# A change to a kernel

A Trainium2 kernel in Tile. Each change is traced through the code before it is run; then its result is given, and at the end why.

## The inputs

From the reference program:

~~~python
D_MODEL = 1024
BATCH = 1
SEQ = 512
DEPTH = 2
N_MIXERS = 3
POOL_WINDOWS = (2, 4, 8, 16)
POOL_GROUPS = len(POOL_WINDOWS)
POOL_GROUP_DIM = D_MODEL // POOL_GROUPS
SGU_CHUNK = 128
SGU_WIDTH = D_MODEL
SGU_HEAD_DIM = 128
SGU_HEADS = SGU_WIDTH // SGU_HEAD_DIM
MLA_HEADS = 16
MLA_Q_LORA = 256
MLA_KV_LORA = 128
MLA_NOPE = 128
MLA_ROPE = 64
MLA_V = 128
ROPE_THETA = 10000.0
Q_BLOCK = 128
D_FF = 4 * D_MODEL
RMS_EPS = 1e-6
LN_EPS = 1e-5
MAX_POS_OFFSET = 4096
N_POOL_LAYERS = len(range(0, DEPTH, N_MIXERS))
N_SGU_LAYERS = len(range(1, DEPTH, N_MIXERS))
N_MLA_LAYERS = len(range(2, DEPTH, N_MIXERS))
DEPTH_2 = 1
HEAD_DIM = 64
D_ATTN = D_MODEL // 2
D_RWKV = D_MODEL - D_ATTN
N_Q_HEADS = D_ATTN // HEAD_DIM
N_KV_HEADS = max(1, N_Q_HEADS // 4)
Q_PER_KV = N_Q_HEADS // N_KV_HEADS
D_KV = N_KV_HEADS * HEAD_DIM
WINDOW = 128
BLOCK = 128
N_BUCKETS = 32
MAX_DISTANCE = 128
N_RWKV_HEADS = D_RWKV // HEAD_DIM
LORA_DECAY = 64
LORA_ICLR = 64
LORA_GATE = 128
def setup_inputs(seed=0):
    out = dict(first_inputs(seed))
    for name, value in second_inputs(seed + 1).items():
        if name != "x":
            out[name + "_2"] = value
    return out
def setup_inputs(seed=0):
    import zlib
    import numpy as np
    out = dict(_drawn_inputs(seed))
    spreads = {}
    factors = {'sgu_ln_g': 2.818,
     'sgu_ln_b': 8.0,
     'norm_mix_post_2': 3.461,
     'norm_ffn_pre_2': 3.413,
     'norm_ffn_post_2': 4.987,
     'sinks_2': 8.0,
     'ln_x_g_2': 4.145,
     'ln_x_b_2': 4.465,
     'conv_b_2': 3.446}
    for name, (base, spread) in spreads.items():
        noise = np.random.default_rng([zlib.crc32(name.encode()), seed]).standard_normal(out[name].shape)
        drawn = base * np.exp(spread * noise) if base else spread * noise
        out[name] = __import__('jax').numpy.asarray(drawn.astype(out[name].dtype))
    for name, factor in factors.items():
        out[name] = (out[name] * factor).astype(out[name].dtype)
    return out
~~~

## The kernel

This version passes the check below. Parts that the changes do not touch are left out, as marked.

~~~python
import math
from contextlib import ExitStack, nullcontext
import concourse.bass as bass
import concourse.tile as tile
from concourse import mybir
F32 = mybir.dt.float32
R32 = mybir.dt.float32r
AF = mybir.ActivationFunctionType
ALU = mybir.AluOpType
AX = mybir.AxisListType
P = 128
T = 512
D = 1024
KD = D // P
HALVES = ((0, T // 2), (T // 2, T))
class Net:
    def __init__(self, tc, ctx, a):
# ... lines 18 to 22 left out
        self.wp = pool("wp", 3)
        self.pool = pool
    def name(self, s):
        self.n += 1
        return f"{s}_{self.n}"
    def psum_pool(self, **tags):
        self.tags = tags
        return self.tc.tile_pool(name=self.name("ps"), bufs=1, space=bass.MemoryType.PSUM)
    def psum(self, tag="mm", bufs=None):
        bufs = self.tags[tag]
        return self.ps.tile([P, T], F32, tag=tag, bufs=bufs, name=self.name("ps"))
    def xs(self, nm):
        return self.xp.tile([P, T], F32, tag="x", bufs=8, name=self.name(nm))
    def split(self, src, hi, lo, eng=None, pin=False):
        self.hi_ins = self.nc.scalar.activation(hi, src, AF.Copy)
        if pin:
            self.tc.keep_in_program_order(self.hi_ins)
        (eng or self.nc.vector).tensor_tensor(out=lo, in0=src, in1=hi.bitcast(F32), op=ALU.subtract)
    def load_w(self, src, a, b, eng=None, pin=False):
        nc = self.nc
        raw = self.wp.tile([P, a, b], F32, tag="raw", bufs=2, name=self.name("raw"))
        nc.sync.dma_start(out=raw, in_=src)
        hi = self.wp.tile([P, a, b], R32, tag="whi", name=self.name("whi"))
# ... lines 46 to 61 stand in the diff
        ins = mm(out, w[0], x[0], start=start, stop=False)
        if pin:
            pin(ins)
        mm(out, w[0], x[1], start=False, stop=False)
        mm(out, w[1], x[0], start=False, stop=stop)
    def by_halves(self, last, then, load=None, n=0, eng=None, at=()):
        units = []
        late = lambda: [load(j, self.nc.gpsimd, j > 1 or eng is not None) for j in range(1, n)]
        r0, r1 = HALVES[0]
        run(last(r0, r1))
        units.append(load(0, eng))
        steps = then(r0, r1)
        free, pin = lambda ins: ins, self.tc.keep_in_program_order
        self.pin_steps = pin if at else free
        if not at:
            run(steps)
            units += late()
        for i, _ in enumerate(last(*HALVES[1], pin if at else None)):
            if i in at:
                next(steps, None)
        if at:
            run(steps)
            units += late()
        self.pin_steps = free
        run(then(*HALVES[1]))
        return units
    def act_pair(self, pool, tag, n=T):
        hi = pool.tile([P, n], R32, tag=tag, name=self.name(tag + "h"))
        lo = pool.tile([P, n], R32, tag=tag, name=self.name(tag + "l"))
        return hi, lo
    def scr(self, n=T, tag="s"):
        return self.sp.tile([P, n], F32, tag=tag, name=self.name(tag))
    def setup(self):
        nc, a, cst = self.nc, self.a, self.cst
        self.ident = cst.tile([P, P], F32, name="ident")
# ... lines 97 to 104 left out
    def load_params(self, rows, key, eng):
        nc = self.nc
        n = sum(ap.shape[0] for _, ap in rows)
        raw = self.sp.tile([P, P], F32, tag="prm", bufs=1, name=f"prm_{key}")
        cols = self.cst.tile([P, n], F32, name=f"pc_{key}")
        at = 0
        where = {}
        for nm, ap in rows:
            eng.dma_start(out=raw[at : at + ap.shape[0], :], in_=ap)
            where[nm] = (at, ap.shape[0])
            at += ap.shape[0]
        ps = self.psum("sm")
        nc.tensor.transpose(ps[:, :n], raw[:n, :], self.ident[:n, :n])
        nc.vector.tensor_copy(cols, ps[:, :n])
        for nm, (o, k) in where.items():
            self.pc[nm] = cols[:, o : o + k]
    def colsum(self, ps, src, r0, r1):
        for b in range(r0 // P, r1 // P):
            self.nc.tensor.matmul(
                ps[:, b : b + 1], src[:, b * P - r0 : (b + 1) * P - r0], self.ones[:, 0:1], start=True, stop=True
# ... lines 125 to 134 left out
        ps = self.psum(tag)
# ... lines 136 to 141 left out
    def sqsum(self, tiles, r0, r1, new=None, eng=None):
        nc = self.nc
        new = new or (lambda: self.scr(r1 - r0))
        acc = new()
        for k, xk in enumerate(tiles):
            dst = acc if k == 0 else new()
# ... lines 148 to 151 left out
    def rms_steps(self, tiles, r0, r1, *how, tag="sm"):
# ... lines 153 to 156 left out
        st = self.psum("ad")
# ... lines 158 to 164 left out
    def ada_load(self, i, col, n, k0, pool, tag, bufs):
        kn = 2048 // n
        raw = pool.tile([P, kn, n], F32, tag=tag, bufs=bufs, name=self.name("ada"))
# ... lines 168 to 170 left out
    def ada_pe(self, ps, part):
        raw, k0, kn, n = part
# ... lines 173 to 175 left out
    def ada_dve(self, acc, part):
        nc = self.nc
        raw, k0, kn, n = part
# ... lines 179 to 186 left out
        ps = self.psum("sm")
        at, todo = 0, []
        for col, n, acc, rows in parts:
# ... lines 190 to 199 left out
    def ada_acc(self, n):
        return self.sp.tile([P, n], F32, tag="adaacc", bufs=3, name=self.name("adaacc"))
    def ada_chunk(self, i, chunk):
        for half in range(2):
# ... lines 204 to 216 left out
    def norm_split1(self, rb, xk, scale, shift, hk, r0=0, r1=T, before=None, last=True):
# ... lines 218 to 224 left out
        hi, lo = hk[0][:, r0:r1], hk[1][:, r0:r1]
# ... lines 226 to 234 left out
    def normer(self, tiles, scale, shift, rms=None):
# ... lines 236 to 246 left out
    def head(self, units, h, after=None):
        pss = [self.psum() for _ in range(2 * len(units))]
        for r0, r1 in HALVES:
# ... lines 250 to 275 left out
    def mlp(self, i, h, g2, extra=iter(()), head=None):
# ... lines 277 to 279 left out
        for g in range(9):
# ... lines 281 to 287 left out
            if pend is not None:
# ... lines 289 to 292 left out
                def put(m, ps, r0, r1):
                    x = self.x[m][:, r0:r1]
                    nc.vector.scalar_tensor_tensor(x, ps[:, 0 : r1 - r0], g2[:, m : m + 1], x, op0=ALU.mult, op1=ALU.add)
# ... lines 296 to 299 left out
    def w2_unit(self, w, g, u, split=True):
# ... lines 301 to 304 left out
    def down(self, pend, put, r0=0, r1=T, pin=None, last=False):
# ... lines 306 to 317 left out
    def first_layer(self):
        nc, a = self.nc, self.a
        with self.tc.tile_pool(name="adp", bufs=1) as adp:
# ... lines 321 to 335 left out
                r = adp.tile([P, T], F32, tag="row", bufs=2, name=self.name("row"))
# ... lines 337 to 343 left out
            rows = [
# ... lines 345 to 351 left out
            xt = [self.wp.tile([P, 2, D], F32, tag=t, bufs=n, name=f"xt{i}") for i, (t, n) in enumerate((("raw", 2), ("raw", 2), ("whi", 3)))]
# ... lines 353 to 362 left out
            xn = [self.wp.tile([P, 2, D], F32, tag="wlo", name=f"xn{i}") for i in range(3)]
# ... lines 364 to 380 left out
            pw = self.wp.tile([P, KD, 256], F32, tag="raw", bufs=2, name="pw")
# ... lines 382 to 397 left out
            pwh = self.wp.tile([P, KD, 256], R32, tag="whi", name="pwh")
            pwl = self.wp.tile([P, KD, 256], R32, tag="wlo", name="pwl")
# ... lines 400 to 427 left out
            w1, pss = [], []
            def part(u):
                if u < 3:
                    w1.append(self.w1_unit(0, u * 256, nc.gpsimd if u < 2 else None))
                cc, ch = 4 * D + u * 256, 3 * D + u * 256
# ... lines 433 to 441 left out
                    r = adp.tile([P, T], F32, tag="row", bufs=2, name=self.name("row"))
# ... lines 443 to 452 left out
            acc, st = self.sqsum(self.x, 0, T), self.psum()
# ... lines 454 to 471 left out
    def load_sgu_spatial(self):
        nc, a = self.nc, self.a
        hi = self.wsp.tile([P, KD, P], R32, name="wshi")
        lo = self.wsp.tile([P, KD, P], R32, name="wslo")
        for q in range(2):
            raw = self.scr().rearrange("p (h s) -> p h s", h=4)
# ... lines 478 to 492 left out
    def sgu_unit(self, q, c, *how):
        src = self.a["sgu_w_in"][0, q * T : (q + 1) * T, c : c + T]
        return self.load_w(src.rearrange("(k p) m -> p k m", p=P), 4, T, *how)
    def sgu(self, h, g1, w):
# ... lines 497 to 499 left out
        st = [self.sp.tile([P, 2, 6], F32, tag="bst", bufs=4, name=f"bst{n}") for n in range(4)]
        mv = self.sp.tile([P, 4, 2], F32, tag="bmv", bufs=1, name="bmv")
        for j in range(2):
# ... lines 503 to 505 left out
            pss = [self.psum() for _ in range(4)]
# ... lines 507 to 518 left out
        nm = self.sp.tile([P, 4], F32, tag="t", bufs=8, name="nm")
# ... lines 520 to 557 left out
        def put(m, ps, r0, r1):
            x = self.x[m][:, r0:r1]
            nc.vector.scalar_tensor_tensor(x, ps[:, 0 : r1 - r0], g1[:, m : m + 1], x, op0=ALU.mult, op1=ALU.add)
        return self.proj_add(a["sgu_w_out"][0], gated, put, SGU_FULL)
    def proj_w(self, w_ap, u):
        return w_ap[:, u * 256 : (u + 1) * 256].rearrange("(k p) m -> p k m", p=P)
    def proj_mm(self, *how, **kw):
        for _ in self.proj_steps(*how, **kw):
            pass
    def proj_steps(self, w, act, pss, r0, r1, k0, k1, pin=None, m0=0):
        for m, ps in enumerate(pss, m0):
# ... lines 569 to 574 left out
    def proj_add(self, w_ap, act, put, full, begun=None):
        load = lambda u: self.load_w(self.proj_w(w_ap, u), KD, 256)
        def unit(u, w, r0, r1, pin=None):
            pss = [self.psum(), self.psum()]
# ... lines 579 to 589 left out
        def rest(r0, r1, pin=None):
            for u, wu in zip(range(full, 4), w):
                if not (begun and wu is begun[0] and r0 == 0):
                    yield from unit(u, wu, r0, r1, pin)
        return rest
    def block2_normer(self):
# ... lines 596 to 602 left out
        def rms(tiles, r0, r1):
# ... lines 604 to 606 left out
            for k, xk in enumerate(tiles):
# ... lines 608 to 615 left out
            st = self.psum("ad")
            for j, ac in enumerate((acc, acf)):
                for b in range(nb):
                    pin(nc.tensor.matmul(
                        st[:, j * nb + b : j * nb + b + 1], ac[:, b * P : (b + 1) * P], self.ones[:, 0:1], start=True, stop=True))
            sm = self.sp.tile([P, 2, nb], F32, tag="m12", bufs=2, name=self.name("m12"))
            nc.vector.tensor_copy(sm.rearrange("p j b -> p (j b)"), st[:, 0 : 2 * nb])
            m2 = self.sp.tile([P, nb], F32, tag="t", bufs=8, name=self.name("m2"))
            nc.vector.scalar_tensor_tensor(m2, sm[:, 0], 1e-6, sm[:, 1], op0=ALU.mult, op1=ALU.add)
            rs2 = self.rstd_from(m2, self.eps12, 1.0 / D, nb)
            m1s.append(sm[:, 0])
# ... lines 627 to 644 left out
        add = None
# ... lines 646 to 650 left out
                pin(add())
            add = lambda x=x, t=t: nc.vector.tensor_tensor(out=x, in0=x, in1=t, op=ALU.add)
        pin(add())
    def as_(self):
        return self.sp.tile([P, T], F32, tag="s", bufs=8, name=self.name("as"))
    def g(self, nm, shape=None):
        return self.mp.tile(shape or [P, T], F32, tag="g", bufs=G_BUFS, name=self.name(nm))
    def ftile(self, src):
        return src
# ... lines 660 to 666 stand in the diff
            self.mc[nm] = t
        self.lw = self.g("lw")
        nc.sync.dma_start(out=self.lw[0:64, :], in_=a["w_decay_up_2"][0])
        nc.sync.dma_start(out=self.lw[64:128, :], in_=a["w_iclr_up_2"][0])
        self.wg = self.mcp.tile([P, T], F32, name="wg")
        nc.sync.dma_start(out=self.wg, in_=a["w_gate_up_2"][0])
        self.oka = self.mcp.tile([P, 4], F32, name="oka")
        nc.vector.tensor_scalar(self.oka, self.pc["k_a"], -1.0, 1.0, op0=ALU.mult, op1=ALU.add)
        self.sinkb = self.mcp.tile([P, 8], F32, name="sinkb")
# ... lines 676 to 684 left out
        ps = self.psum("sm")
# ... lines 686 to 689 left out
        nc.sync.dma_start(out=self.fd, in_=f[0:8, :].unsqueeze(1).to_broadcast([8, P, 384]))
    def proj_tile(self, w, m, h):
        ps = self.psum()
        s = slice(m * P, (m + 1) * P)
# ... lines 694 to 698 left out
    def mixer_tile(self, c, ps):
        nc = self.nc
        t = self.xs(f"p{c}_") if c < 4 else self.g(f"p{c}_")
        if c < 6:
            nc.scalar.copy(t, ps)
# ... lines 704 to 709 left out
    def mixer_first(self, pss):
        nc = self.nc
        self.om = self.mcp.tile([P, 14], F32, name="om")
        nc.vector.tensor_scalar(self.om, self.pc["rwkv_shift_mix"], -1.0, 1.0, op0=ALU.mult, op1=ALU.add)
        self.pt = {}
        for c, ps in zip((18, 19, 10, 11, 6, 7), pss):
# ... lines 716 to 719 left out
    def mixer_proj(self, h, finish):
        nc = self.nc
        pin = self.tc.keep_in_program_order
        def proj(c, w):
            ps = self.psum()
            s = slice(c % 2 * P, (c % 2 + 1) * P)
# ... lines 726 to 731 left out
        nc.gpsimd.memset(self.rst.rearrange("p (c t) -> p c t", t=CH)[:, :, 0:1], 0.0)
# ... lines 733 to 735 left out
        both = lambda gr, f: [f(pr[2 * gr + i]) for i in range(2)]
# ... lines 737 to 782 left out
        t = self.wp.tile([P, 2, 32, 32], F32, tag="whi", bufs=3, name="nt")
# ... lines 784 to 786 left out
        ps = self.psum()
# ... lines 788 to 800 left out
    def small_inverses(self):
# ... lines 802 to 804 left out
        prod = self.wp.tile([P, B * B], F32, tag="wlo", bufs=3, name="prod")
        nc.gpsimd.memset(Tv, 0.0)
        nc.gpsimd.memset(Tv.rearrange("p i c -> p (i c)")[:, 0 : B * B : B + 1], 1.0)
        for j in range(B - 1):
            m, n = B - 1 - j, j + 1
            p3 = prod[:, 0 : m * n].rearrange("p (i c) -> p i c", c=n)
            nc.vector.tensor_tensor(
                out=p3, in0=Tv[:, j, 0:n].unsqueeze(1).to_broadcast([P, m, n]),
                in1=N[:, j, n:B].unsqueeze(2).to_broadcast([P, m, n]), op=ALU.mult)
            nc.vector.tensor_tensor(out=Tv[:, n:B, 0:n], in0=Tv[:, n:B, 0:n], in1=p3, op=ALU.add)
        for h in range(8):
            j, e = h // 2, h % 2
            td = self.td[e]
            dst = bass.AP(td.tensor, td.offset + j * P + e * 64, [[TD_CHUNK // 2, 16], [T, 32], [1, 32]])
            nc.sync.dma_start(out=dst, in_=Tv[16 * h : 16 * h + 16])
    def attn_kv(self):
# ... lines 821 to 823 left out
        for kv in range(2):
            t = self.mcp.tile([P, 2, T], F32, name=f"kz{kv}")
# ... lines 826 to 828 left out
            self.kz.append(t)
        ps = self.psum()
        for n in range(4):
            nc.tensor.transpose(ps[:, n * P : (n + 1) * P], vt[:, n * P : (n + 1) * P], self.ident)
        self.vt = self.g("vt")
        nc.scalar.copy(self.vt, ps)
    def attention(self, hq, n):
        nc = self.nc
        if n == 0:
            self.bias = self.g("bias")
            for e in range(2):
                src = self.fd[2 * hq + e]
                src = bass.AP(src.tensor, src.offset + 127, [[383, P], [1, 256]])
                nc.sync.dma_start(out=self.bias[:, e * 256 : e * 256 + 256], in_=src)
# ... lines 843 to 846 left out
        lo = P if n == 0 else 0
        w = 256 - lo
        b3 = lambda t: t.rearrange("p (e k) -> p e k", e=2)[:, :, lo:256]
        ps = self.psum("at")
# ... lines 851 to 855 left out
        nm = self.sp.tile([P, 2], F32, tag="nm", bufs=3, name=self.name("nm"))
        sm = self.sp.tile([P, 2], F32, tag="sm", bufs=3, name=self.name("sm"))
        nc.vector.tensor_reduce(out=nm, in_=sc[:, :, 0 : w + 1], axis=AX.X, op=ALU.max, negate=True)
        for e in range(2):
            nc.scalar.activation(
                sc[:, e, 0 : w + 1], sc[:, e, 0 : w + 1], AF.Exp, bias=nm[:, e : e + 1], accum_out=sm[:, e : e + 1])
# ... lines 862 to 865 left out
    def attention_out(self, hq, n, sc):
        nc = self.nc
        kv, lo = hq // 2, P if n == 0 else 0
        b3 = lambda t: t.rearrange("p (e k) -> p e k", e=2)[:, :, lo:256]
        tps = self.psum("at")
        for e in range(2):
            for b in range(lo // P, 2):
                nc.tensor.transpose(
                    tps[:, e * 256 + b * P : e * 256 + (b + 1) * P], sc[:, e, b * P - lo : (b + 1) * P - lo], self.ident)
# ... lines 875 to 882 stand in the diff
                    pT[:, e * 256 + b * P : e * 256 + (b + 1) * P], start=b == lo // P, stop=b == 1)
        hi, lo_ = self.mixin[hq]
# ... lines 885 to 1014 stand in the diff
        b3 = lambda t, p=slice(0, P): t[p].unsqueeze(2).to_broadcast([t[p].shape[0], 4, CH])
        m, v = t("om"), t("ov")
        nc.vector.tensor_reduce(out=m, in_=o, axis=AX.X, op=ALU.add)
        nc.vector.scalar_tensor_tensor(o, b3(m), -1.0 / 64, o, op0=ALU.mult, op1=ALU.add)
        sq = self.scr(256).rearrange("p (j m) -> p j m", j=4)
        nc.scalar.activation(sq, o, AF.Square, scale=0.125)
        nc.vector.tensor_reduce(out=v, in_=sq, axis=AX.X, op=ALU.add)
        rs = t("ors")
        nc.gpsimd.tensor_scalar(v, v, 64e-5, None, op0=ALU.add)
        nc.gpsimd.tensor_tensor(out=rs, in0=v, in1=self.mhalf[:, 0:4], op=ALU.pow)
        ob = self.r_q
        for e in range(2):
            p = slice(e * 64, e * 64 + 64)
            nc.vector.tensor_tensor(out=ob[p, :, p], in0=o[p], in1=b3(rs, p), op=ALU.mult)
        ps = self.psum("nm")
        for j in range(4):
            nc.tensor.transpose(ps[:, j * P : (j + 1) * P], ob[:, j, :], self.ident)
        for e in range(2):
            p = slice(e * 64, e * 64 + 64)
            eng = nc.scalar.copy if e else nc.vector.tensor_copy
            eng(self.ot[p, :, c % 2 * CH : (c % 2 + 1) * CH], ps[p].rearrange("p (j m) -> p j m", j=4)[:, :, p])
    def rwkv_out(self, n):
        nc = self.nc
        ns = slice(n * P, (n + 1) * P)
        o = self.ot
        gps = self.psum("at" if n == 3 else "nm")
        for j in range(4):
            cs = slice(j * P, (j + 1) * P)
            nc.tensor.matmul(gps[:, cs], self.wg[:, cs], self.pt[19][:, ns], start=True, stop=True)
# ... lines 1044 to 1047 left out
        for j in range(4):
            hi, lo = self.mixin[4 + j]
            self.split(o[:, j, :], hi[:, ns], lo[:, ns])
    def mixer(self, h, c1, finish, close, w_out):
        nc = self.nc
        self.cd = self.dp.tile([5, 4, P, T], F32, name="cd")
        self.f_mid = self.mcp.tile([P, 4, NCH], F32, name="f_mid")
        self.f_car = self.mcp.tile([P, 4, NCH], F32, name="f_car")
        self.mhalf = self.mcp.tile([P, 16], F32, name="mhalf")
        nc.vector.memset(self.mhalf, -0.5)
        self.bonus = [None] * 4
        self.ad = self.dp.tile([8, 4 * AD_BLOCK], F32, name="ad")
        self.ot = self.mcp.tile([P, 4, P], F32, name="ot")
        self.mixer_consts(c1)
        self.mixer_proj(h, finish)
# ... lines 1063 to 1069 stand in the diff
        def block(n=1):
            for _ in range(n):
                b = next(todo, None)
                if b:
# ... lines 1074 to 1097 stand in the diff
                pin = self.tc.keep_in_program_order
                self.proj_mm(w[0], self.mixin, pss[0], 0, T, 0, 4, pin)
                self.proj_mm(w[1], self.mixin, pss[1][0:1], 0, T // 2, 0, KD, pin)
            self.rwkv_norm(c, o)
            if c == NCH - 1:
                w.append(self.load_w(self.proj_w(w_out, 2), KD, 256, nc.gpsimd, True))
                self.proj_mm(w[1], self.mixin, pss[1][1:], 0, T // 2, 0, KD, pin, m0=1)
            if c % 2:
                self.rwkv_out(c // 2)
            if c + 2 < NCH:
                loc[c + 2] = self.rwkv_local(c + 2)
        return w, pss
    def ffn2(self, h, head, out):
# ... lines 1111 to 1114 left out
        gr = self.hid.tile([P, 2, T], F32, tag="gr", bufs=1, name="gr")
        nc.sync.dma_start(out=gr.rearrange("p j m -> p (j m)"), in_=a["norm_ffn_post_2"][0].partition_broadcast(P))
# ... lines 1117 to 1124 left out
        def residual(n):
            for j in range(2):
                ps = self.psum("sm" if j else "ad")
                for k in range(4):
                    nc.tensor.transpose(ps[:, k * P : (k + 1) * P], self.x[j * 4 + k][:, n * P : (n + 1) * P], self.ident)
                nc.scalar.copy(xt[n][:, j, :], ps)
        def down(n, j, w2, hid):
            ps = self.psum()
            ns = slice(n * P, (n + 1) * P)
            for kk, (hi, lo) in enumerate(hid):
                w = w2[kk // 2]
                s = slice(j * T, (j + 1) * T)
                self.mm3(ps, (hi[:, ns], lo[:, ns]), (w[0][:, kk % 2, s], w[1][:, kk % 2, s]), kk == 0, kk == len(hid) - 1)
            return ps
        pend = None
        for g in range(9):
            if g < 8:
                hid = []
                for u in range(2):
# ... lines 1144 to 1146 left out
                    for m in range(2):
                        t = conv(product(m, wg), c + m)
                        nc.scalar.activation(t, t, AF.Gelu_apprx_tanh)
                        gate.append(t)
                    wv = None if head else self.ffn_unit(2 * u + 4 * g + 1)
                    for m in range(2):
# ... lines 1153 to 1155 left out
                        self.split(t, *hh)
                        hid.append(hh)
            if pend is not None:
                w2 = [self.w2_unit(a["w_ffn_down_2"][0], g - 1, u, False) for u in range(2)]
                for n in range(4):
                    if g == 2:
                        residual(n)
                    for j in range(2):
                        ps, to = down(n, j, w2, pend), f[n][:, j, :]
# ... lines 1165 to 1187 left out
class Prep:
    def __init__(self, n, j):
        self.n, self.j = n, j
        self.cs = slice(j * P, (j + 1) * P)
# ... lines 1192 to 1195 left out
        for rows, bias in ((slice(0, 64), "w0"), (slice(64, 128), "a0")):
# ... lines 1197 to 1202 left out
    def decay(self):
        n, nc, j, sg = self.n, self.n.nc, self.j, self.sg
        v3 = lambda t: t.rearrange("p (c t) -> p c t", t=CH)
        L = n.scr()
        nc.vector.tensor_tensor_scan(L, n.rst, sg, 0.0, op0=ALU.mult, op1=ALU.add)
        lm = n.sp.tile([P, NCH], F32, tag="lm", bufs=2, name=n.name("lm"))
        nc.vector.tensor_copy(lm, v3(L)[:, :, MID])
        mid = n.f_mid[:, j, :]
        nc.scalar.activation(mid, lm, AF.Exp, scale=-DECAY)
        nc.vector.tensor_tensor(
            out=v3(L), in0=v3(L), in1=lm.unsqueeze(2).to_broadcast([P, NCH, CH]), op=ALU.subtract)
        nc.vector.tensor_tensor(out=sg, in0=L, in1=sg, op=ALU.subtract)
        eb = n.scr()
        nc.scalar.activation(sg, sg, AF.Exp, scale=-DECAY)
        nc.scalar.activation(eb, L, AF.Exp, scale=DECAY)
        nc.scalar.activation(L, L, AF.Exp, scale=-DECAY)
        self.er, self.eb, self.ea = L, eb, sg
        nc.vector.tensor_tensor(
            out=n.f_car[:, j, 0 : NCH - 1], in0=v3(L)[:, 0 : NCH - 1, CH - 1], in1=mid[:, 1:NCH], op=ALU.mult)
    def keys(self):
        n, nc, pc, j = self.n, self.n.nc, self.n.pc, self.j
        ps = n.psum()
        kk = n.g("kk")
        nc.vector.tensor_copy(
            kk.rearrange("p (n e m) -> p n e m", n=4, e=2), n.kn[:, j % 2].unsqueeze(3).to_broadcast([P, 4, 2, 64]))
        for b in range(4):
            ns = slice(b * P, (b + 1) * P)
            n.tc.keep_in_program_order(nc.tensor.transpose(ps[:, ns], kk[:, ns], n.ident))
        nc.vector.scalar_tensor_tensor(kk, n.pt[10 + j], pc["k_k"][:, j : j + 1], ps, op0=ALU.mult, op1=ALU.mult)
        at = self.ea
        nc.vector.scalar_tensor_tensor(at, kk, -1.0, at, op0=ALU.mult, op1=ALU.mult)
        nc.sync.dma_start(out=n.cd[0, j], in_=at)
        nc.vector.tensor_tensor(out=kk, in0=kk, in1=self.av, op=ALU.mult)
        nc.vector.tensor_tensor(out=kk, in0=kk, in1=self.eb, op=ALU.mult)
        nc.sync.dma_start(out=n.cd[2, j], in_=kk)
        self.at, self.bt = at, kk
    def scores(self):
        n, nc, j = self.n, self.n.nc, self.j
        for e in range(2):
            p = slice(e * 64, e * 64 + 64)
            ps = n.psum()
            for b in range(4):
                ns = slice(b * P, (b + 1) * P)
                n.tc.keep_in_program_order(nc.tensor.matmul(ps[:, ns], self.bt[p, ns], self.at[p, ns], start=True, stop=True))
            sc = n.ada_acc(T)
            nc.scalar.copy(sc, ps)
            h = 2 * j + e
            ad = n.ad[h]
            nc.sync.dma_start(
                out=bass.AP(ad.tensor, ad.offset, [[P, P], [AD_BLOCK, 4], [1, P]]),
                in_=sc.rearrange("p (n t) -> p n t", n=4))
            nc.sync.dma_start(
                out=n.nt[16 * h : 16 * h + 16], in_=bass.AP(ad.tensor, ad.offset, [[AD_BLOCK // 4, 16], [P, 32], [1, 32]]))
    def rest(self):
# ... lines 1257 to 1259 left out
        nc.sync.dma_start(out=n.cd[1, j], in_=self.er)
# ... lines 1261 to 1263 left out
        nc.sync.dma_start(out=n.cd[3, j], in_=eb)
        nc.vector.scalar_tensor_tensor(av, av, pc["r_k"][:, j : j + 1], r, op0=ALU.mult, op1=ALU.mult)
    def bonus(self):
        n, nc = self.n, self.n.nc
        ps = n.psum()
        n.tc.keep_in_program_order(nc.tensor.matmul(ps, n.mc["bd64"], self.av, start=True, stop=True))
        b = n.g("bonus")
        nc.scalar.copy(b, ps)
        n.bonus[self.j] = b
CN = {}
DVE_CHUNKS = (0, 5)
# ... lines 1275 to 1286 stand in the diff
TD_CHUNK = CH * T + 64
DECAY = math.exp(-0.5)
def run(steps):
    while True:
        try:
            next(steps)
        except StopIteration as e:
            return e.value
def make_consts():
    import numpy as np
    parts, at = [], 0
    def put(name, arr):
        nonlocal at
        full = np.zeros((P, arr.shape[1]), np.float32)
        full[: arr.shape[0]] = arr
        CN[name] = (at, at + arr.shape[1])
        at += arr.shape[1]
        parts.append(full)
    put("ident", np.eye(P))
    s_, t_ = np.arange(P)[:, None], np.arange(P)[None, :]
    band, band0 = [], []
    for win in (2, 4, 8, 16):
        near = (s_ <= t_) & (t_ < s_ + win)
        band.append((near / float(win) - (s_ == t_))[:, 16:])
        band0.append(near / np.minimum(t_ + 1.0, win) - (s_ == t_))
    put("band", np.concatenate(band, axis=1))
# ... lines 1313 to 1322 stand in the diff
    put("hsel", hs.reshape(P, 32))
    put("bd64", half)
    rel = 255 - np.arange(384)
    inside = (rel >= 0) & (rel < 128)
    nn = np.maximum(rel, 0)
    large = 16 + (np.log(np.maximum(nn, 1) / 16.0) / math.log(8.0) * 16).astype(np.int64)
    bucket = np.where(nn < 16, nn, np.minimum(large, 31))
    put("onehot", (np.arange(32)[:, None] == bucket[None, :]) & inside[None, :])
    put("winmask", np.tile(np.where(inside, 0.0, -1e30)[None, :], (8, 1)))
    return np.concatenate(parts, axis=1).astype(np.float32)
CONSTS = make_consts()
def build(tc, out, stop=99, **a):
    with ExitStack() as ctx:
# ... lines 1336 to 1338 left out
        n.hp = n.pool("hp", 16)
        n.pc = {}
        cps = ctx.enter_context(ExitStack())
        n.ps = cps.enter_context(n.psum_pool(mm=6, sm=1, ad=1))
# ... lines 1343 to 1348 left out
        with ExitStack() as c1:
            n.hid = c1.enter_context(tc.tile_pool(name="hid", bufs=24))
            with tc.tile_pool(name="wsp", bufs=1) as n.wsp:
                def extra():
                    rows = [
# ... lines 1354 to 1356 left out
                    rows += [(nm, a[nm + "_2"].rearrange("i (r p) -> (i r) p", p=P)) for nm in (
                        "norm_mix_pre", "norm_mix_post", "norm_ffn_pre", "norm_ffn_post", "rwkv_shift_mix",
                        "w0", "a0", "k_k", "k_a", "ln_x_g")]
                    rows.append(("r_k", a["r_k_2"].rearrange("i (r h) n -> (i r) (h n)", h=2)))
                    n.load_params(rows, "b", nc.gpsimd)
                    yield
                    for ch in (1, 0, 2):
                        yield from n.ada_chunk(1, ch)
                    n.load_sgu_spatial()
                    yield
                    dp0 = n.pool("dp0", space=bass.MemoryType.DRAM)
                    n.td_all = dp0.tile([2, NCH * TD_CHUNK], F32, name="td")
                    zt = n.scr()
                    nc.gpsimd.memset(zt, 0.0)
                    m = 2 * NCH * TD_CHUNK // P // 9
                    nc.sync.dma_start(
                        out=bass.AP(n.td_all.tensor, n.td_all.offset, [[9 * m, P], [m, 9], [1, m]]),
                        in_=zt[:, 0:m].unsqueeze(1).to_broadcast([P, 9, m]))
                    yield
                    for ch in (4, 3, 5):
                        yield from n.ada_chunk(1, ch)
# ... lines 1378 to 1389 left out
        with ExitStack() as c1:
            n.mcp = c1.enter_context(tc.tile_pool(name="mcp", bufs=1))
            n.mp = c1.enter_context(tc.tile_pool(name="mp", bufs=G_BUFS))
            n.dp = c1.enter_context(tc.tile_pool(name="dp", bufs=1, space=bass.MemoryType.DRAM))
            pss = n.head(units, h)
# ... lines 1395 to 1397 left out
            w_out = a["w_out_2"][0]
            with ExitStack() as c2:
                w, pss = n.mixer(h, c2, finish, cps.close, w_out)
                mix = [n.g("mix") for _ in range(4)] + [n.kz[j // 2][:, j % 2, :] for j in range(4)]
                put = lambda m, ps, r0, r1: nc.scalar.copy(mix[m][:, r0:r1], ps[:, 0 : r1 - r0])
# ... lines 1403 to 1411 left out
            rows = a["conv_w_2"][0].rearrange("j (r p) -> (j r) p", p=P)
# ... lines 1413 to 1423 left out
        with ExitStack() as c1:
            n.hid = c1.enter_context(tc.tile_pool(name="hid2", bufs=16))
# ... lines 1426 to 1453 left out
~~~

## The check

Each version is built for the chip and then run in the instruction-level simulator with its race detector on. The run must end, and the outputs must be finite and agree with the reference within bounds. A version can fail by a data race, a semaphore race, a deadlock, NaN or inf, wrong values, a read of memory that it has not written, or a refusal by the build. The simulator fills memory that was never written with NaN and refuses most reads of bytes that still belong to an earlier tile. Tile gives a tile its slot at its first write; tiles of one tag take their slots in the order in which the code first writes them, while other ready work may be reordered; a deadlock over slots is found when the kernel is built.

## Change 1, to the kernel above

~~~diff
--- before.py
+++ after.py
@@ -46,16 +46,14 @@
         lo = self.wp.tile([P, a, b], R32, tag="wlo", name=self.name("wlo"))
         self.split(raw, hi, lo, eng, pin)
         return hi, lo
-    def load_w4(self, src, tile, eng):
+    def load_w4(self, src):
+        raw = self.wp.tile([P, KD, 256], F32, tag="raw", bufs=2, name=self.name("raw"))
+        self.nc.sync.dma_start(out=raw, in_=src)
         hi = self.wp.tile([P, KD, 256], R32, tag="whi", name=self.name("whi"))
         lo = self.wp.tile([P, KD, 256], R32, tag="wlo", name=self.name("wlo"))
-        raws = []
-        for j in range(4):
-            raw = tile("raw").rearrange("p (k m) -> p k m", k=2)
-            self.nc.sync.dma_start(out=raw, in_=src[:, 2 * j : 2 * j + 2, :])
-            raws.append(raw)
-        for j in range(4):
-            self.split(raws[j], hi[:, 2 * j : 2 * j + 2, :], lo[:, 2 * j : 2 * j + 2, :], eng)
+        for j in range(0, KD, 2):
+            k = slice(j, j + 2)
+            self.split(raw[:, k, :], hi[:, k, :], lo[:, k, :])
         return hi, lo
     def mm3(self, out, w, x, start, stop, pin=None):
         mm = self.nc.tensor.matmul
@@ -660,7 +658,7 @@
     def mixer_consts(self, c1):
         nc, a = self.nc, self.a
         self.mc = {}
-        for nm in ("mask4", "lvl", "hsel", "bd64"):
+        for nm in ("mask2", "lvl", "hsel", "bd64"):
             c0, c1_ = CN[nm]
             t = self.mcp.tile([P, c1_ - c0], F32, name="c_" + nm)
             nc.sync.dma_start(out=t, in_=a["consts"][:, c0:c1_])
@@ -875,8 +873,8 @@
         pT = self.sp.tile([P, T], F32, tag="s", bufs=8, name=self.name("pT"))
         nc.scalar.copy(b3(pT), b3(tps))
         ops = self.psum("at")
-        for e in range(2):
-            for b in range(lo // P, 2):
+        for b in range(lo // P, 2):
+            for e in range(2):
                 m = n - 1 + b
                 nc.tensor.matmul(
                     ops[e * 64 : e * 64 + 64, 0:P], self.vt[:, m * P + kv * 64 : m * P + kv * 64 + 64],
@@ -885,130 +883,116 @@
         self.split(ops[:, 0:P], hi[:, n * P : (n + 1) * P], lo_[:, n * P : (n + 1) * P])
     def rings(self):
         nc = self.nc
-        w = lambda tag, nm, n: [
-            self.wp.tile([P, 2048], F32, tag=tag, bufs=n, name=f"{nm}{i}") for i in range(n)]
-        hi, lo, raw = w("whi", "rhi", 3), w("wlo", "rlo", 3), w("raw", "rraw", 2)
-        q = lambda t, i: t[:, i * 1024 : (i + 1) * 1024].rearrange("p (j k m) -> p j k m", j=4, k=2)
-        self.r_bb = [q(hi[1], 0), q(hi[1], 1)]
-        self.r_ba = [q(hi[i // 2 * 2], i % 2) for i in range(4)]
-        self.r_tm = [raw[i // 2][:, (i % 2) * 1024 : (i % 2 + 1) * 1024].rearrange("p (k j m) -> p k j m", k=2, j=4) for i in range(4)]
-        self.r_a = [lo[i].rearrange("p (j k m) -> p j k m", j=4, k=4) for i in (1, 2, 0)]
-        self.r_bv = [self.g(f"bv{i}", [P, 4, P]) for i in range(2)]
-        self.r_tv = [self.g(f"tv{i}", [P, 4, P]) for i in range(3)]
-        for t in (hi[1], hi[0], hi[2]):
-            nc.gpsimd.memset(t, 0.0)
-        h = [self.hp.tile([P, T], F32, tag="h", name=f"rh{i}") for i in range(13)]
-        j4 = lambda t: t.rearrange("p (j m) -> p j m", j=4)
-        k2 = lambda t: t.rearrange("p (k j m) -> p k j m", k=2, j=2)
-        self.r_t, self.r_x, self.r_u = [j4(t) for t in h[0:2]], j4(h[2]), [j4(t) for t in h[3:6]]
-        self.r_r = [k2(h[6]), k2(h[7])]
-        self.r_z = [[k2(h[8]), k2(h[9])], [k2(h[10]), k2(h[11])]]
-        self.r_q = j4(h[12])
+        hi, lo = [self.wp.tile([P, 4, T], F32, tag=t, bufs=3, name="r" + t) for t in ("whi", "wlo")]
+        h = [self.hp.tile([P, 4, P], F32, tag="h", name=f"rh{i}") for i in range(13)]
+        g = [self.g("rg", [P, 4, P]) for _ in range(4)]
+        flat = lambda t: t.rearrange("p j m -> p (j m)")
+        two = lambda t: [flat(t)[:, i * 256 : i * 256 + 256].rearrange("p (j m) -> p j m", j=4) for i in range(2)]
+        pair = lambda t, i: t[:, i * 2 : i * 2 + 2, :].rearrange("p i m -> p (i m)").rearrange("p (j k m) -> p j k m", j=4, k=2)
+        self.r_s, self.r_tv = h[0:2], h[2:4]
+        self.r_l = [pair(hi, 0), pair(hi, 1), pair(lo, 0)]
+        self.r_ab = [t.rearrange("p j (k m) -> p j k m", k=2) for t in h[4:7]]
+        self.r_bk, self.r_zv = h[7:10], h[10:13]
+        self.r_uv = [lo[:, 2].rearrange("p (j m) -> p j m", j=4), lo[:, 3].rearrange("p (j m) -> p j m", j=4), g[0]]
+        self.r_u = two(g[1]) + two(g[2])[0:1]
+        self.r_x = two(g[2])[1]
+        self.r_q = g[3]
+        nc.gpsimd.memset(self.r_q, 0.0)
+        self.r_r = [self.mcp.tile([P, 2, CH], F32, name=f"r1{i}") for i in range(2)]
         part = [self.hp.tile([P, T], R32, tag="h", name=f"rp{i}") for i in range(3)]
         part += [self.mp.tile([P, T], R32, tag="g", bufs=G_BUFS, name=f"rp{i}") for i in range(3, 8)]
         self.mixin[4:8] = [(part[2 * j], part[2 * j + 1]) for j in range(4)]
-        for t in [*self.r_bv, self.r_q]:
-            nc.gpsimd.memset(t, 0.0)
     def rwkv_local(self, c):
         nc = self.nc
-        ba, bb, bv = self.r_ba[c % 4], self.r_bb[c % 2], self.r_bv[c % 2]
+        S, TV, L, AB = self.r_s[c % 2], self.r_tv[c % 2], self.r_l[c % 3], self.r_ab[c % 3]
+        BK, ZV, UV = self.r_bk[c % 3], self.r_zv[c % 3], self.r_uv[c % 3]
         cs = slice(c * CH, (c + 1) * CH)
         for e in range(2):
-            p = slice(e * 64, e * 64 + 64)
-            es = slice(e * 64, e * 64 + 64)
-            for kind, dst in ((2, bb[p, :, 0, es]), (0, ba[p, :, 0, es]), (3, bb[p, :, 1, es]), (1, ba[p, :, 1, es]), (4, bv[p, :, es])):
+            p, q = HALF[e], HALF[1 - e]
+            for kind, dst in ((2, S[p, :, p]), (3, S[p, :, q]), (0, L[p, :, 0, p]), (1, L[p, :, 1, p]), (4, TV[p, :, q])):
                 nc.sync.dma_start(out=dst, in_=self.cd[kind, :, p, cs].rearrange("j p t -> p j t"))
-        A = self.r_a[c % 3]
-        ar = self.ada_acc(T).rearrange("p (j m t) -> p j m t", j=4, m=2)
-        for m in range(2):
-            nc.sync.dma_start(out=ar[:, :, m, :], in_=self.cd[m, :, :, cs].rearrange("j p t -> p j t"))
-        for j in range(4):
-            if j % 2 == 0:
-                ps = self.psum("lo")
-            for i in range(2):
-                at = (j % 2 * 2 + i) * P
-                nc.tensor.matmul(ps[:, at : at + P], bb[:, j, i, :], ar[:, j, :, :], start=True, stop=True)
-            half = ps[:, j % 2 * 256 : j % 2 * 256 + 256].rearrange("p (k t) -> p k t", k=4)
-            e2 = lambda t: t.rearrange("p k (e t) -> p k e t", e=2)
-            nc.vector.tensor_tensor(
-                out=e2(A[:, j]), in0=half.unsqueeze(2).to_broadcast([P, 4, 2, CH]),
-                in1=e2(self.mc["mask4"].rearrange("p (k m) -> p k m", k=4)), op=ALU.mult)
-        p3 = lambda t: t.rearrange("p (j m) -> p j m", j=4)
-        T32, X, U32 = self.r_t[c % 2], self.r_x, self.r_u[c % 3]
-        for e in range(2):
             td = self.td[e]
             nc.sync.dma_start(
-                out=T32[e * 64 : e * 64 + 64], in_=bass.AP(td.tensor, td.offset + c * TD_CHUNK, [[T, 64], [1, T]]))
+                out=TV[p, :, p], in_=bass.AP(td.tensor, td.offset + c * TD_CHUNK + e * CH, [[T, CH], [P, 4], [1, CH]]))
+        m2 = self.mc["mask2"].rearrange("p (m t) -> p m t", m=2)
+        for j2 in (0, 2):
+            ps = self.psum("lo").rearrange("p (j e m t) -> p j e m t", j=2, e=2, m=2)
+            for j in range(2):
+                for e in range(2):
+                    p = HALF[e]
+                    nc.tensor.matmul(ps[:, j, e], S[p, j2 + j, :], L[p, j2 + j, :, p], start=True, stop=True)
+            for e in range(2):
+                p, q = HALF[e], HALF[1 - e]
+                b = lambda r: m2[r].unsqueeze(1).to_broadcast([CH, 2, 2, CH])
+                nc.vector.tensor_tensor(out=AB[p, j2 : j2 + 2], in0=ps[p, :, e], in1=b(p), op=ALU.mult)
+                nc.vector.tensor_tensor(out=L[q, j2 : j2 + 2, :, p], in0=ps[q, :, e], in1=b(q), op=ALU.mult)
+        X, U = self.r_x, self.r_u[c % 3]
+        p4 = lambda t: t.rearrange("p (j m) -> p j m", j=4)
         ps = self.psum("lo")
         for j in range(4):
-            nc.tensor.transpose(ps[:, j * P : (j + 1) * P], T32[:, j, :], self.ident)
-        nc.scalar.copy(U32, p3(ps))
+            nc.tensor.transpose(ps[:, j * P : (j + 1) * P], TV[:, j, :], self.ident)
+        for e in range(2):
+            p, q = HALF[e], HALF[1 - e]
+            nc.scalar.copy(U[p], p4(ps)[p, :, p])
+            nc.vector.tensor_copy(ZV[q, :, p], p4(ps)[q, :, p])
+            nc.scalar.copy(UV[q, :, p], p4(ps)[q, :, p])
+        c4 = lambda t: t[:, 0:256].rearrange("p (j m) -> p j m", j=4)
+        ps = c4(self.psum("lo"))
+        for j in range(4):
+            for p in HALF:
+                nc.tensor.matmul(ps[p, j], AB[p, j, 0], TV[p, j, p], start=True, stop=True)
+        nc.vector.tensor_tensor(out=X, in0=ps, in1=self.mc["lvl"].unsqueeze(1).to_broadcast([P, 4, CH]), op=ALU.mult)
+        ps = c4(self.psum("lo"))
+        for j in range(4):
+            for p in HALF:
+                nc.tensor.matmul(ps[p, j], X[p, j], U[p, j], start=True, stop=True)
+        nc.vector.tensor_tensor(out=U, in0=U, in1=ps, op=ALU.add)
         ps = self.psum("lo")
         for j in range(4):
-            nc.tensor.matmul(ps[:, j * P : (j + 1) * P], A[:, j, 0, :], T32[:, j, :], start=True, stop=True)
-        nc.vector.tensor_tensor(out=X, in0=p3(ps), in1=self.mc["lvl"].unsqueeze(1).to_broadcast([P, 4, P]), op=ALU.mult)
-        ps = self.psum("lo")
-        for j in range(4):
-            nc.tensor.matmul(ps[:, j * P : (j + 1) * P], X[:, j, :], U32[:, j, :], start=True, stop=True)
-        U = U32
-        nc.vector.tensor_tensor(out=U, in0=U32, in1=p3(ps), op=ALU.add)
-        tm = [self.r_tm[c % 4][:, 0], self.r_tm[c % 4][:, 1], self.r_tv[c % 3]]
-        for i in range(3):
-            ps = self.psum("lo")
-            for j in range(4):
-                nc.tensor.transpose(ps[:, j * P : (j + 1) * P], bv[:, j, :] if i == 2 else bb[:, j, i, :], self.ident)
-            nc.scalar.copy(tm[i], p3(ps))
-        return ba, tm, A, U
-    def rwkv_chain(self, c, loc, Z, gr, o):
-        nc = self.nc
-        ba, tm, A, U = loc
-        js = (2 * gr, 2 * gr + 1)
-        p3 = lambda t: t.rearrange("p (j m) -> p j m", j=2)
-        at = lambda ps, j: ps[:, (j % 2) * P : (j % 2 + 1) * P]
-        ps = self.psum("ch")
-        for j in js:
-            if Z is not None:
-                nc.tensor.matmul(at(ps, j), ba[:, j, 0, :], Z[:, j % 2, :], start=True, stop=False)
-            nc.tensor.matmul(at(ps, j), A[:, j, 2, :], tm[2][:, j, :], start=Z is None, stop=True)
-        r1ub = self.r_r[gr]
-        r1, ub = r1ub[:, 0], r1ub[:, 1]
-        nc.scalar.copy(r1, p3(ps[:, 0:256]))
+            nc.tensor.transpose(ps[:, j * P : (j + 1) * P], S[:, j, :], self.ident)
+        nc.scalar.copy(BK, p4(ps))
+        return L, AB, U, BK, ZV, UV
+    def rwkv_chain(self, c, loc, gr, o):
+        nc = self.nc
+        L, AB, U, BK, ZV, UV = loc
+        js = slice(2 * gr, 2 * gr + 2)
+        je = [(i, 2 * gr + i, e) for i in range(2) for e in range(2)]
+        new = lambda: self.psum("ch")[:, 0:P].rearrange("p (j m) -> p j m", j=2)
+        r1 = self.r_r[gr]
+        rows = lambda e: slice(0, P) if c else HALF[1 - e]
+        ps = new()
+        for i, j, e in je:
+            p, r = HALF[e], rows(e)
+            nc.tensor.matmul(ps[p, i], L[r, j, 0, p], ZV[r, j, p], start=True, stop=True)
+        nc.scalar.copy(r1, ps)
         yield
-        ps = self.psum("ch")
-        for j in js:
-            nc.tensor.matmul(at(ps, j), U[:, j, :], r1[:, j % 2, :], start=True, stop=True)
-        nc.scalar.copy(ub, p3(ps[:, 0:256]))
+        ps = new()
+        for i, j, e in je:
+            p = HALF[e]
+            nc.tensor.matmul(ps[p, i], U[p, j], r1[p, i], start=True, stop=True)
+        for p in HALF:
+            nc.scalar.copy(UV[p, js, p], ps[p])
         yield
-        Zn = None
         if c < NCH - 1:
-            ps = self.psum("ch")
-            for j in js:
-                nc.tensor.matmul(at(ps, j), tm[0][:, j, :], ub[:, j % 2, :], start=True, stop=False)
-                nc.tensor.matmul(at(ps, j), tm[1][:, j, :], tm[2][:, j, :], start=False, stop=True)
-            Zt = self.r_z[gr][c % 2]
-            Zn, zf = Zt[:, 0], Zt[:, 1]
-            fc = lambda j: self.f_car[:, j, c : c + 1]
-            if Z is None:
-                for j in js:
-                    nc.vector.tensor_scalar(Zn[:, j % 2, :], at(ps, j), fc(j), None, op0=ALU.mult)
-            else:
-                for j in js:
-                    nc.gpsimd.tensor_scalar(zf[:, j % 2, :], Z[:, j % 2, :], fc(j), None, op0=ALU.mult)
-                for j in js:
-                    nc.vector.scalar_tensor_tensor(
-                        Zn[:, j % 2, :], at(ps, j), fc(j), zf[:, j % 2, :], op0=ALU.mult, op1=ALU.add)
+            ps = new()
+            for i, j, e in je:
+                p = HALF[e]
+                nc.tensor.matmul(ps[p, i], BK[:, j, p], UV[:, j, p], start=True, stop=True)
+            zn = self.r_zv[(c + 1) % 3]
+            for p in HALF:
+                to, f = zn[p, js, p], self.f_car[p, js, c].unsqueeze(2).to_broadcast([CH, 2, CH])
+                if c:
+                    nc.vector.tensor_tensor(out=to, in0=ps[p], in1=ZV[p, js, p], op=ALU.add)
+                nc.vector.tensor_tensor(out=to, in0=to if c else ps[p], in1=f, op=ALU.mult)
         yield
-        ps = self.psum("ch")
-        for j in js:
-            if Z is not None:
-                nc.tensor.matmul(at(ps, j), ba[:, j, 1, :], Z[:, j % 2, :], start=True, stop=False)
-            nc.tensor.matmul(at(ps, j), A[:, j, 1, :], ub[:, j % 2, :], start=Z is None, stop=False)
-            nc.tensor.matmul(at(ps, j), A[:, j, 3, :], tm[2][:, j, :], start=False, stop=True)
-        for e in range(2):
-            p = slice(e * 64, e * 64 + 64)
-            eng = nc.scalar.copy if e else nc.vector.tensor_copy
-            eng(o[p, js[0] : js[0] + 2, :], p3(ps[:, 0:256])[p, :, e * 64 : e * 64 + 64])
-        return Zn
+        ps = new()
+        for j in (0, 1):
+            for e in range(2):
+                p, r, jj = HALF[e], rows(e), 2 * gr + j
+                nc.tensor.matmul(ps[p, j], L[r, jj, 1, p], ZV[r, jj, p], start=True, stop=False)
+            for p in HALF:
+                nc.tensor.matmul(ps[p, j], AB[p, 2 * gr + j, 1], UV[p, 2 * gr + j, p], start=False, stop=True)
+        nc.vector.tensor_copy(o[:, js, :], ps)
     def rwkv_norm(self, c, o):
         nc = self.nc
         t = lambda nm: self.sp.tile([P, 4], F32, tag="t", bufs=8, name=self.name(nm))
@@ -1063,7 +1047,6 @@
         close()
         self.mixin = [None] * 8
         self.ps = c1.enter_context(self.psum_pool(at=3, lo=2, ch=2, nm=1))
-        Z = [None, None]
         self.rings()
         blocks = [(hq, n) for hq in range(4) for n in range(4)]
         ahead, todo = [], iter(blocks)
@@ -1074,24 +1057,21 @@
                     ahead.append(self.attention(*b))
                 if len(ahead) > 1 or not b and ahead:
                     ahead.pop(0)()
-        def raw4():
-            raw = self.wp.tile([P, 4, T], F32, tag="raw", bufs=2, name="wraw")
-            it = iter(range(4))
-            return lambda nm: raw[:, next(it), :]
         block(AHEAD)
         loc = {0: self.rwkv_local(0), 1: self.rwkv_local(1)}
         for c in range(NCH):
             o = self.ada_acc(256).rearrange("p (j m) -> p j m", j=4)
-            steps = [self.rwkv_chain(c, loc[c], Z[gr], gr, o) for gr in range(2)]
+            steps = [self.rwkv_chain(c, loc[c], gr, o) for gr in range(2)]
             for _ in range(3):
                 for st in steps:
                     next(st)
                 if _ == 0:
                     block(PER[c * 2])
-            Z = [run(st) for st in steps]
+            for st in steps:
+                run(st)
             block(PER[c * 2 + 1])
             if c == NCH - 2:
-                w = [self.load_w4(self.proj_w(w_out, u), f, getattr(nc, W4) if W4 else None) for u, f in enumerate((raw4(), self.xs))]
+                w = [self.load_w4(self.proj_w(w_out, u)) for u in range(2)]
             if c == NCH - 1:
                 block(len(blocks))
                 pss = [[self.psum(t) for _ in range(2)] for t in ("lo", "at")]
@@ -1275,12 +1255,12 @@
 DVE_U = 3
 AHEAD = 4
 AT = ((0, 8, 14), (), (0, 8, 14), (0, 8, 14, 44))
-W4 = None
 PER = [1] * 16
 SGU_FULL, OUT_FULL = 2, 2
 XB = (0, 112, 224, 336, 384)
 G_BUFS = 26
 CH = 64
+HALF = (slice(0, CH), slice(CH, 2 * CH))
 NCH = T // CH
 MID = CH // 2 - 1
 AD_BLOCK = P * P + P
@@ -1313,10 +1293,9 @@
     put("band0", np.concatenate(band0, axis=1))
     i = np.arange(P)
     half = (i[:, None] // CH) == (i[None, :] // CH)
-    s_, t_ = i[:, None] % CH, i[None, :] % CH
-    strict, incl = half & (s_ < t_), half & (s_ <= t_)
-    put("mask4", np.concatenate([strict, incl, strict, incl], axis=1))
-    put("lvl", half & (s_ >= CH // 2) & (t_ < CH // 2))
+    s_, t_ = i[:, None] % CH, i[None, :CH]
+    put("mask2", np.concatenate([s_ < t_, s_ <= t_], axis=1))
+    put("lvl", (s_ >= CH // 2) & (t_ < CH // 2))
     hs = np.zeros((P, 4, 8))
     for j in range(4):
         hs[i, j, 2 * j + i // CH] = 1
~~~

### Trace

1. The hunks in order.
- `load_w4`: one [128,8,256] tile of tag "raw" (bufs=2), four splits into "whi"/"wlo".
- `mixer_consts`: "mask2" replaces "mask4".
- `attention_out`: `b` outside, `e` inside, into `ops` (tag "at").
- `rings`: one "whi" and one "wlo" tile, 13 "h" tiles, 4 "g" tiles, two `r1` tiles; only `r_q` is zeroed.
- `rwkv_local`: S, TV, L, AB, BK, ZV, UV rings; matmuls on K=64 halves `HALF[e]` into "lo" tiles.
- `rwkv_chain`: K=64 and K=128 matmuls into "ch" tiles; state carried in `r_zv`.
- `mixer`: `Z`, `raw4` removed.
- Constants: `W4` out, `HALF` in, "mask2" [128,128], "lvl" [128,64].

2. `load_w4`. The tile is 8·256·4 = 8192 bytes a partition, equal to the old [P,4,T]. The rings no longer hold "raw" slots and hold one of three "whi" and "wlo" slots. At c = 6 two loads take the two free ones. At c = 7 the `load_w` of unit 2 needs the ring's slot: `r_l` and `r_uv` are last read by the chain of c = 7, traced before it. No cycle over slots shows.

3. `attention_out`. For n > 0 the order is (b0,e0) start, (b0,e1) start, (b1,e0) stop, (b1,e1) stop. Does the second start clear the first group's bits? The Trainium skill, "PSUM — Partial Sum Buffer", gives the zero region as the bank times the quadrants written. `ops[0:64]` is quadrants 0-1, `ops[64:128]` quadrants 2-3, so the groups are independent. Both operands span 128 partitions: one row tile. This reorder is sound.

4. Who writes what is read, c = 0. S: `S[p,:,p]` and `S[p,:,q]` for both e cover all 128×4×128. TV: `TV[p,:,q]` from `cd[4]` and `TV[p,:,p]` from `td` cover it too. L: DMAs write `L[p,:,0,p]`, `L[p,:,1,p]`; `L[q, j2:j2+2, :, p]` writes the other blocks. ZV: `ZV[q,:,p]` by `tensor_copy`; `ZV[p,:,p]` is unwritten at c = 0, and `rows(e)` is `HALF[1-e]` then, so only the q rows are read; `if c:` skips the add. UV: `UV[q,:,p]` in local, `UV[p,js,p]` in the chain before `UV[:, j, p]` is read. For c ≥ 1 `zn[p,js,p]` of chunk c-1 supplies the diagonal. No unwritten byte is read.

5. Ring indices. local(c+2) is traced after chain(c): mod-3 slot (c+2)%3 differs from c%3 and (c+1)%3, e.g. c = 3 writes slot 2 while chain 4 reads slot 1. `zn` at c = 6 is `r_zv[1]`, read at c = 7; local(7) wrote only its q blocks. S and TV (mod 2) are used inside local alone.

6. First score matmuls, j2 = 0. `ps` is one "lo" tile, [128,512] fp32 = 2 KiB, one bank. The line is `matmul(ps[:, j, e], S[p, j2+j, :], L[p, j2+j, :, p], start=True, stop=True)`.
- j=0, e=0: operands on partitions 0-63, output partitions 0-127, columns 0-127.
- j=0, e=1: operands on partitions 64-127, output partitions 0-127, columns 128-255.
- j=1: the same pair at columns 256-383 and 384-511.
The operands' start partition sets the row tile, so the row position runs 0, 64, 0, 64, back to back, and all four write quadrants 0-3 of one bank.

7. Are those four writes ordered? The Trainium skill, "TensorE: Matmul & The Clock Gate", states that matmuls start and end in program order, but that matmuls in distinct row groups run concurrently, starting a few ns apart. Queue order thus does not keep e=0 and e=1 apart in time. The PSUM page already cited warns that different row tiles may not access one bank at once, that software must synchronise them, and that two such writes to one bank × quadrant raise the collision error at four or more columns; these have 128. Tile gives two TensorE instructions queue order only and does not cover writes from different row tiles into one bank. The column ranges are disjoint, but no wait would stand between two TensorE instructions even if they overlapped, and no full-row matmul lies between. The old line used `bb[:, j, i, :]` over 128 partitions, and `Prep.scores` takes `ps = n.psum()` inside its `e` loop, one bank per row tile. The new loop shares the bank: an unordered PSUM bank conflict, in `rwkv_local(0)`, for j2 = 0 and 2, in every chunk.

8. The other half matmuls. `matmul(ps[p, j], AB[p,j,0], TV[p,j,p])` and the X·U product alternate rows 0/64 with output partitions 0-63/64-127: same bank, different quadrants. By the bank × quadrant reading they are apart; by the plain bank rule they collide too. The last chain stage at c = 0 is sharper: `L[r,...]` with r = q writes `ps[p,j]` from row tile q, then `AB[p,...]` accumulates into the same `ps[p,j]` from row tile p. Order (e0: row 64 → out 0-63), (e1: row 0 → out 64-127), (row 0 → out 0-63), (row 64 → out 64-127). Same quadrants, two row tiles: a second instance, met later.

9. Accumulation flags there. For each j both starts sit in separate quadrants and the stops follow; j = 1's start clears bits only after j = 0's group is complete. The sums are right in program order.

10. Operand legality. Each `tensor_tensor` takes one PSUM input. SBUF pairs start together: `to`/`f` on p, `ZV[p]` with PSUM `ps[p]`. `nc.scalar.copy(U[p], ...)` and `nc.vector.tensor_copy(ZV[q,:,p], ...)` read one bank from two engines; Tile serialises same-bank pairs of two engines. GpSimd only memsets SBUF. The `td` pattern `[[T,CH],[P,4],[1,CH]]` at offset e·64 matches the `j*P + e*64` of `small_inverses`.

11. Values. `ps[p,:,e]` holds kind 2 against kinds 0/1, masked strict/inclusive: old A0, A1. `ps[q,:,e]` holds kind 3 products: old A2, A3, stored in `L[q,...,p]`, contracted with v in `ZV[q,:,p]`. The transpose of TV puts `TV[p,:,q]` at rows q, columns p, which is head e's v. `(ps + ZV)·f` equals the old `ps·fc + Z·fc`. No mismatch appears.

12. Space. "g" tiles drop from five to four in `rings`; "mask2" and "lvl" shrink by 1792 bytes against 1024 added for `r1`. No growth.

13. Weighing. Coverage, indices, flags, values and space close. The fault of step 7 is structural: it stands in the instruction stream on every schedule, at the first local call, ahead of step 8's instance. A refusal at build is possible, but the printed lines show no such check. The forecast is a PSUM bank conflict between row tiles 0 and 64, reported as a data race.

Verdict before the run: it fails with a data race (chance of passing: 17 in 100).

### Result

The version failed with a data race.

~~~text
PsumBankConflict: PSUM bank conflict (core 0): PE WRITE(ps_1360_8652) and the earlier PE WRITE(ps_1360_8652) both use PSUM bank 3, partitions 0-31, and nothing orders them: the earlier instruction is PE instruction #5224 and engine PE is only synchronized with PE instructions through #5221. PSUM collision: two Tensor Engine matmuls from different row tiles (stationary operands at SBUF partitions 0 and 64, tiling mode 64x128) write the same PSUM bank quadrant (partitions 0-127 and 0-127) without ordering. The PE array runs different row tiles of one tiling mode concurrently; on trn2 this is NRT error 1004 (PSUM_COLLISION) at 4 or more fp32 columns per matmul and silently wrong sums at 1-2 columns.
Prior Instruction I-8653 :  PE Matmult wait:S[DMAHW0_49]>=448 out=[dt.float32@ps_1360_8652_set:[[512, 128], [1, 128]]] in=[dt.float32@rwhi_8515_set:[[2048, 64], [128, 2], [1, 64]], dt.float32@rh0_8517_set:[[512, 64], [1, 128]]] start_tensor_calc=True stop_tensor_calc=True tile_size=(64, 128) tile_position=(0, 0) 
Current Instruction I-8654 :  PE Matmult wait:S[DMAHW1_49]>=448 out=[dt.float32@ps_1360_8652_set+128:[[512, 128], [1, 128]]] in=[dt.float32@rwhi_8515_set+131136:[[2048, 64], [128, 2], [1, 64]], dt.float32@rh0_8517_set+32768:[[512, 64], [1, 128]]] start_tensor_calc=True stop_tensor_calc=True tile_size=(64, 128) tile_position=(64, 0) 
~~~

## Trying a fix

Step 7 found it: I-8653 and I-8654 are its e=0 and e=1 products, positions (0, 0) and (64, 0), in bank 3. Each row tile needs its own bank. Step 8's c = 0 output stage repeats the slip; a zeroed state restores full-row operands there.

~~~diff
--- before.py
+++ after.py
@@ -899,4 +899,5 @@
         self.r_q = g[3]
         nc.gpsimd.memset(self.r_q, 0.0)
+        nc.gpsimd.memset(self.r_zv[0], 0.0)
         self.r_r = [self.mcp.tile([P, 2, CH], F32, name=f"r1{i}") for i in range(2)]
         part = [self.hp.tile([P, T], R32, tag="h", name=f"rp{i}") for i in range(3)]
@@ -916,15 +917,12 @@
                 out=TV[p, :, p], in_=bass.AP(td.tensor, td.offset + c * TD_CHUNK + e * CH, [[T, CH], [P, 4], [1, CH]]))
         m2 = self.mc["mask2"].rearrange("p (m t) -> p m t", m=2)
-        for j2 in (0, 2):
-            ps = self.psum("lo").rearrange("p (j e m t) -> p j e m t", j=2, e=2, m=2)
-            for j in range(2):
-                for e in range(2):
-                    p = HALF[e]
-                    nc.tensor.matmul(ps[:, j, e], S[p, j2 + j, :], L[p, j2 + j, :, p], start=True, stop=True)
-            for e in range(2):
-                p, q = HALF[e], HALF[1 - e]
-                b = lambda r: m2[r].unsqueeze(1).to_broadcast([CH, 2, 2, CH])
-                nc.vector.tensor_tensor(out=AB[p, j2 : j2 + 2], in0=ps[p, :, e], in1=b(p), op=ALU.mult)
-                nc.vector.tensor_tensor(out=L[q, j2 : j2 + 2, :, p], in0=ps[q, :, e], in1=b(q), op=ALU.mult)
+        for e in range(2):
+            p, q = HALF[e], HALF[1 - e]
+            ps = self.psum("lo").rearrange("p (j m t) -> p j m t", j=4, m=2)
+            for j in range(4):
+                nc.tensor.matmul(ps[:, j], S[p, j, :], L[p, j, :, p], start=True, stop=True)
+            b = lambda r: m2[r].unsqueeze(1).to_broadcast([CH, 4, 2, CH])
+            nc.vector.tensor_tensor(out=AB[p], in0=ps[p], in1=b(p), op=ALU.mult)
+            nc.vector.tensor_tensor(out=L[q, :, :, p], in0=ps[q], in1=b(q), op=ALU.mult)
         X, U = self.r_x, self.r_u[c % 3]
         p4 = lambda t: t.rearrange("p (j m) -> p j m", j=4)
@@ -960,9 +958,8 @@
         new = lambda: self.psum("ch")[:, 0:P].rearrange("p (j m) -> p j m", j=2)
         r1 = self.r_r[gr]
-        rows = lambda e: slice(0, P) if c else HALF[1 - e]
         ps = new()
         for i, j, e in je:
-            p, r = HALF[e], rows(e)
-            nc.tensor.matmul(ps[p, i], L[r, j, 0, p], ZV[r, j, p], start=True, stop=True)
+            p = HALF[e]
+            nc.tensor.matmul(ps[p, i], L[:, j, 0, p], ZV[:, j, p], start=True, stop=True)
         nc.scalar.copy(r1, ps)
         yield
@@ -989,6 +986,6 @@
         for j in (0, 1):
             for e in range(2):
-                p, r, jj = HALF[e], rows(e), 2 * gr + j
-                nc.tensor.matmul(ps[p, j], L[r, jj, 1, p], ZV[r, jj, p], start=True, stop=False)
+                p, jj = HALF[e], 2 * gr + j
+                nc.tensor.matmul(ps[p, j], L[:, jj, 1, p], ZV[:, jj, p], start=True, stop=False)
             for p in HALF:
                 nc.tensor.matmul(ps[p, j], AB[p, 2 * gr + j, 1], UV[p, 2 * gr + j, p], start=False, stop=True)
~~~

Each e now fills one bank with four 128-column products from one row tile, still two "lo" tiles a chunk. At c = 0 the zeroed diagonal adds nothing. No tile is added. The open risk is the output stage, where a 64-row product accumulates after a 128-row one in the same quadrants: another tiling mode, which the message does not describe as concurrent. Faults behind the first stop are also unseen. Chance of passing: 73 in 100.

The patched version passed the check.

The check accepts the separate banks, and a 64-row product that follows a 128-row one in one quadrant; the patched version was not run on a chip. It cures the fault, giving up the e alternation and the c = 0 half-row reads, also in the chain's first stage, where no quadrant met two row tiles. No hunk was tested alone. "Each row tile needs its own bank" holds only for row tiles of one tiling mode that write shared quadrants with nothing to order them. "still two "lo" tiles a chunk" counts the score products; `rwkv_local` takes six.

## Why change 1 failed

The rule is in the Trainium skill, "PSUM — Partial Sum Buffer": matmuls from different row tiles of one tiling mode may not write one bank × quadrant unordered. The earlier kernel was protected by the 128-partition operand `bb[:, j, i, :]`, one row tile.

A chip would be harmed: at 128 columns a matmul, above the threshold of four, the page gives error 1004.

The trace in hindsight. Steps 6 and 7 decided the case, and they hold.

Settled: the build did not refuse. Step 8's products in one bank but different quadrants stand in the patched version, so the check accepts them. Step 8's second instance, the output stage at c = 0, is removed there; it was never run alone. Step 10 rested on left-out lines that define `self.td`; the patched version keeps that access pattern and passed. The step's sentence that each `tensor_tensor` takes one PSUM input is too wide: for c > 0 the product with `f` takes none. None takes two, which is what the rule asks.

To carry over. When full-height matmuls are split into K=64 halves, write down for each product the operands' start partition and the output's bank and quadrants, and compare every pair that nothing orders, adjacent or not; two row tiles of one tiling mode that write the same bank × quadrant may not stay unordered, even with disjoint columns: cures are, for example, separate PSUM tiles, full-row operands again for one of the products, or a wait or an explicit drain between them.
